# A change to a kernel

A Trainium2 kernel in Tile. Each change is traced through the code before it is run; then its result is given, and at the end why.

## The inputs

From the reference program:

~~~python
D_MODEL = 1024
BATCH = 1
SEQ = 1024
DEPTH = 1
N_MIXERS = 2
EPS = 1e-6
GDN_QK_HEADS = 8
GDN_V_HEADS = 16
GDN_HEAD_DIM = 128
GDN_CONV = 4
GDN_CHUNK = 64
GDN_QK_W = GDN_QK_HEADS * GDN_HEAD_DIM
GDN_V_W = GDN_V_HEADS * GDN_HEAD_DIM
GDN_CONV_W = 2 * GDN_QK_W + GDN_V_W
GDN_IN = GDN_CONV_W + GDN_V_W + 2 * GDN_V_HEADS
NSA_HEADS = 16
NSA_GROUPS = 4
NSA_HPG = NSA_HEADS // NSA_GROUPS
NSA_HEAD_DIM = 64
NSA_CMP_LEN = 32
NSA_CMP_STRIDE = 16
NSA_SLC_LEN = 64
NSA_TOP_K = 8
NSA_WINDOW = 512
NSA_QBLOCK = 128
NSA_Q_W = NSA_HEADS * NSA_HEAD_DIM
NSA_KV_W = NSA_GROUPS * NSA_HEAD_DIM
NSA_IN = 2 * NSA_Q_W + 6 * NSA_KV_W + 3 * NSA_HEADS
REL_BUCKETS = 32
REL_MAX_DIST = 128
NEG_INF = -1e30
kernel_name = 'hybrid_gdn_nsa_adaln'
_drawn_inputs = setup_inputs
def setup_inputs(seed: int = 0) -> dict:
    key = jax.random.key(seed)
    ks = jax.random.split(key, 20)
    n_a = (DEPTH + N_MIXERS - 1) // N_MIXERS
    n_b = DEPTH // N_MIXERS
    nrm = lambda k, shape, scale: jax.random.normal(k, shape, jnp.float32) * scale
    dt = jnp.exp(jax.random.uniform(ks[7], (n_a, GDN_V_HEADS), jnp.float32, math.log(1e-3), math.log(1e-1)))
    return {
        'x': nrm(ks[0], (BATCH, SEQ, D_MODEL), 1.0),
        'c': nrm(ks[1], (BATCH, D_MODEL), 1.0),
        'ada_w': nrm(ks[2], (DEPTH, D_MODEL, 3 * D_MODEL), D_MODEL ** -0.5),
        'ada_b': nrm(ks[3], (DEPTH, 3 * D_MODEL), 0.01),
        'norm_g': 1.0 + nrm(ks[4], (DEPTH, D_MODEL), 0.05),
        'gdn_w_in': nrm(ks[5], (n_a, D_MODEL, GDN_IN), D_MODEL ** -0.5),
        'gdn_conv_w': nrm(ks[6], (n_a, GDN_CONV, GDN_CONV_W), GDN_CONV ** -0.5),
        'gdn_a_log': jnp.log(jax.random.uniform(ks[8], (n_a, GDN_V_HEADS), jnp.float32, 1.0, 16.0)),
        'gdn_dt_bias': dt + jnp.log(-jnp.expm1(-dt)),
        'gdn_norm_w': 1.0 + nrm(ks[9], (n_a, GDN_HEAD_DIM), 0.05),
        'gdn_w_out': nrm(ks[10], (n_a, GDN_V_W, D_MODEL), GDN_V_W ** -0.5),
        'nsa_w_in': nrm(ks[11], (n_b, D_MODEL, NSA_IN), D_MODEL ** -0.5),
        'nsa_cmp_pos': nrm(ks[12], (n_b, 2, NSA_CMP_LEN, NSA_HEAD_DIM), 0.1),
        'nsa_cmp_w1': nrm(ks[13], (n_b, 2, NSA_CMP_LEN * NSA_HEAD_DIM, NSA_HEAD_DIM), (NSA_CMP_LEN * NSA_HEAD_DIM) ** -0.5),
        'nsa_cmp_w2': nrm(ks[14], (n_b, 2, NSA_HEAD_DIM, NSA_HEAD_DIM), NSA_HEAD_DIM ** -0.5),
        'nsa_w_out': nrm(ks[15], (n_b, NSA_Q_W, D_MODEL), NSA_Q_W ** -0.5),
        'rel_bias': nrm(ks[16], (REL_BUCKETS, NSA_HEADS), 0.5),
        'final_g': 1.0 + nrm(ks[17], (D_MODEL,), 0.05),
    }
def setup_inputs(seed=0):
    import zlib
    import numpy as np
    out = dict(_drawn_inputs(seed))
    spreads = {}
    factors = {'ada_b': 5.087}
    for name, (base, spread) in spreads.items():
        noise = np.random.default_rng([zlib.crc32(name.encode()), seed]).standard_normal(out[name].shape)
        drawn = base * np.exp(spread * noise) if base else spread * noise
        out[name] = jnp.asarray(drawn.astype(out[name].dtype))
    for name, factor in factors.items():
        out[name] = (out[name] * factor).astype(out[name].dtype)
    return out
~~~

## The kernel

This version passes the check below. Parts that the changes do not touch are left out, as marked.

~~~python
import itertools
from contextlib import ExitStack
import concourse.bass as bass
import concourse.tile as tile
from concourse import mybir
from concourse._compat import with_exitstack
from concourse.masks import make_identity
F32 = mybir.dt.float32
F32R = mybir.dt.float32r
BF16 = mybir.dt.bfloat16
AF = mybir.ActivationFunctionType
ALU = mybir.AluOpType
PSUM = bass.MemoryType.PSUM
DRAM = bass.MemoryType.DRAM
P = 128
EPS = 1e-6
NEG = -1e30
LAG = 4
NLAST = 3
START = 20000
D_R, D_V, D_S = 500, 600, 700
ON_PE = ()
EV_ACT = (0, 1, 3, 5, 7)
XB, WB = 8, 3
MM_HALF = 3 * 8
MM = 216
@with_exitstack
def gdn_layer(ctx: ExitStack, tc: tile.TileContext, x, c, ada_w, ada_b, norm_g, w_in, conv_w, a_log, dt_bias,
              norm_w, w_out, final_g, out):
    nc = tc.nc
    B, T, D = x.shape
    KT = D // P
    NT = T // P
    HQ = 8
    HV = 16
    NTAP = conv_w.shape[1]
    TH = 512
    NHALF = T // TH
    NCT = 32
# ... lines 40 to 43 left out
    dram = ctx.enter_context(tc.tile_pool(name="dram", bufs=1, space=DRAM))
    const = ctx.enter_context(tc.tile_pool(name="const", bufs=1))
    wpool = ctx.enter_context(tc.tile_pool(name="wpool", bufs=2))
    ident = const.tile([P, P], F32, name="ident")
    make_identity(nc, ident)
    ones = const.tile([P, P], F32, name="ones")
    nc.gpsimd.memset(ones, 1.0)
    neg_half = const.tile([P, 8], F32, name="neg_half")
    nc.gpsimd.memset(neg_half, -0.5)
    pos_half = const.tile([P, 8], F32, name="pos_half")
    nc.gpsimd.memset(pos_half, 0.5)
    eps_c = const.tile([P, 1], F32, name="eps_c")
    nc.gpsimd.memset(eps_c, EPS)
    act0 = const.tile([P, 1], F32, name="act0")
    nc.scalar.activation(act0, eps_c, AF.Silu)
    triu = const.tile([P, P], F32, name="triu")
    nc.gpsimd.affine_select(triu, ones, pattern=[[1, P]], compare_op=ALU.is_ge, fill=0.0, base=0,
                            channel_multiplier=-1)
    mask = const.tile([P, P], F32, name="mask")
    nc.vector.tensor_scalar(mask, triu, -1.0, -NEG, op0=ALU.add, op1=ALU.mult)
    cols = const.tile([P, 41], F32, name="cols")
    taps = const.tile([P, NTAP, NCT], F32, name="taps")
    scale_c = const.tile([P, KT], F32, name="scale_c")
    shift_c = const.tile([P, KT], F32, name="shift_c")
    normw_c = cols[:, 40:41]
    GS = [P, NT, HV]
    beta = const.tile(GS, F32, name="beta")
    ngc = const.tile(GS, F32, name="ngc")
    egc = const.tile(GS, F32, name="egc")
    negc = const.tile(GS, F32, name="negc")
    kdec = const.tile(GS, F32, name="kdec")
    gle = const.tile(GS, F32, name="gle")
    o_dram = dram.tile([HV, P, T], F32, name="o_dram")
    gc_dram = dram.tile([NT, HV, P], F32, name="gc_dram")
    gate_dram = dram.tile([KT, P], F32, name="gate_dram")
    sh = ExitStack()
    hpool = sh.enter_context(tc.tile_pool(name="hpool", bufs=1, side="right"))
    h_hi = hpool.tile([P, KT, T], F32R, name="h_hi")
    h_lo = hpool.tile([P, KT, T], F32R, name="h_lo")
    def split(raw, hi, lo):
        nc.scalar.copy(hi, raw)
        nc.gpsimd.tensor_tensor(lo, raw, hi.bitcast(F32), op=ALU.subtract)
    wv = w_in.rearrange("(k p) n -> p k n", p=P)
    def load_w(c0, m, pool, hi_tag="whi", lo_tag="wlo", bufs=2):
        hi = pool.tile([P, KT, P], F32R, name=hi_tag, tag=hi_tag, bufs=bufs)
        lo = pool.tile([P, KT, P], F32R, name=lo_tag, tag=lo_tag, bufs=bufs)
        for k4 in range(0, KT, 4):
            ks = slice(k4, k4 + 4)
            raw = wpool.tile([P, 4, P], F32, name="wraw", tag="wraw", bufs=3)
            nc.sync.dma_start(out=raw[:, :, :m], in_=wv[:, ks, c0:c0 + m])
            split(raw[:, :, :m], hi[:, ks, :m], lo[:, ks, :m])
        return hi, lo
    def project_k(w, m, half, ps, k):
        hi, lo = w
        s = slice(half * TH, (half + 1) * TH)
        nc.tensor.matmul(ps[:m], lhsT=hi[:, k, :m], rhs=h_hi[:, k, s], start=(k == 0), stop=False)
        nc.tensor.matmul(ps[:m], lhsT=hi[:, k, :m], rhs=h_lo[:, k, s], start=False, stop=False)
        nc.tensor.matmul(ps[:m], lhsT=lo[:, k, :m], rhs=h_hi[:, k, s], start=False, stop=(k == KT - 1))
    pp = ctx.enter_context(tc.tile_pool(name="pp", bufs=1, space=PSUM))
    nbuf = {"pj": 2, "tr": 2}
    banks = ["pj", "pj", "ks", "oq", "ts", "pot"]
    def bank(tag, shape=(P, TH)):
        return pp.tile(list(shape), F32, name=tag, tag=tag, bufs=nbuf.get(tag, 1))
    p0 = ExitStack()
    q0 = p0.enter_context(tc.tile_pool(name="q0", bufs=1))
    rows = q0.tile([41, P], F32, name="rows")
    nc.scalar.dma_start(out=rows[0:8], in_=c.rearrange("b (k p) -> (b k) p", p=P))
    nc.scalar.dma_start(out=rows[8:16], in_=norm_g.rearrange("b (k p) -> (b k) p", p=P))
    nc.scalar.dma_start(out=rows[16:40], in_=ada_b.rearrange("b (k p) -> (b k) p", p=P))
    nc.scalar.dma_start(out=rows[40:41], in_=norm_w)
    crow = q0.tile([P, P], F32, name="crow")
    nc.scalar.dma_start(out=crow, in_=conv_w.rearrange("j (k p) -> (j k) p", p=P))
    pt = bank("tr")
    nc.tensor.transpose(pt[:, :41], rows, ident[:41, :41])
    nc.scalar.copy(cols[:, 8:], pt[:, 8:41])
    nc.scalar.activation(cols[:, 0:8], pt[:, 0:8], AF.Silu)
    ptc = bank("tr", (P, P))
    nc.tensor.transpose(ptc, crow, ident)
    nc.scalar.copy(taps.rearrange("p j k -> p (j k)"), ptc)
    xT = q0.tile([P, KT, T], F32, name="xT")
    rstd = q0.tile([P, NT], F32, name="rstd")
    xts, diags = [], []
    av = ada_w.rearrange("(k p) (s i n) -> p k s i n", p=P, s=3, n=P)
    was, accss = {}, {}
    def x_load(t):
        xt = q0.tile([P, D], F32, name="xt", tag="xt", bufs=XB)
        nc.sync.dma_start(out=xt, in_=x[t * P:(t + 1) * P, :])
        xts.append(xt)
    def x_stat(t):
        r = rstd[:, t:t + 1]
        xn = q0.tile([P, D], BF16, name="xn", tag="xn", bufs=1)
        nc.scalar.activation(xn, xts[t], AF.Square, scale=D ** -0.5, accum_out=r)
        nc.gpsimd.tensor_tensor(r, r, eps_c, op=ALU.add)
        nc.gpsimd.tensor_tensor(r, r, neg_half[:, :1], op=ALU.pow)
        dg = q0.tile([P, P], F32, name="dg", tag="dg", bufs=4)
        nc.gpsimd.tensor_tensor(dg, ident, r.to_broadcast([P, P]), op=ALU.mult)
        diags.append(dg)
    def x_turn(t):
        for kk in range(2):
            px = bank(banks[(2 * t + kk) % 6], (P, 4, P))
            for j in range(4):
                nc.tensor.matmul(px[:, j], lhsT=xts[t][:, (4 * kk + j) * P:(4 * kk + j + 1) * P], rhs=diags[t],
                                 start=True, stop=True)
            if kk == 0 and t in EV_ACT:
                nc.scalar.copy(xT[:, 0:4, t * P:(t + 1) * P], px)
            else:
                nc.vector.tensor_copy(xT[:, 4 * kk:4 * kk + 4, t * P:(t + 1) * P], px)
    def ada_load(i):
        wa = q0.tile([P, KT, 2, P], F32, name="wa", tag="wa", bufs=WB)
        for s in range(2):
            nc.sync.dma_start(out=wa[:, :, s], in_=av[:, :, s, i])
        was[i] = wa
    def ada_slice(wa, accs, ks=range(KT)):
        for k in ks:
            if k == 0:
                nc.vector.tensor_scalar_mul(accs, wa[:, 0], cols[:, 0:1])
            else:
                nc.vector.scalar_tensor_tensor(accs, wa[:, k], cols[:, k:k + 1], accs, op0=ALU.mult, op1=ALU.add)
    def ada(i, ks=range(KT)):
        if i not in accss:
            accss[i] = q0.tile([P, 2, P], F32, name="accs", tag="accs", bufs=3)
        ada_slice(was[i], accss[i], ks)
    def modulate(i):
        pm = bank("tr")
        for s in range(2):
            if i in ON_PE:
                for k in range(KT):
                    nc.tensor.matmul(pm[:, s:s + 1], lhsT=was[i][:, k, s], rhs=cols[:, k:k + 1], start=(k == 0),
                                     stop=(k == KT - 1))
            else:
                nc.tensor.matmul(pm[:, s:s + 1], lhsT=accss[i][:, s], rhs=ones[:, 0:1], start=True, stop=True)
        nc.vector.tensor_tensor(shift_c[:, i:i + 1], pm[:, 0:1], cols[:, 16 + i:17 + i], op=ALU.add)
        nc.vector.tensor_scalar(scale_c[:, i:i + 1], pm[:, 1:2], cols[:, 24 + i:25 + i], 1.0, op0=ALU.add,
                                op1=ALU.add)
        nc.vector.tensor_tensor(scale_c[:, i:i + 1], scale_c[:, i:i + 1], cols[:, 8 + i:9 + i], op=ALU.mult)
        for hf in range(NHALF):
            s = slice(hf * TH, (hf + 1) * TH)
            nc.scalar.activation(xT[:, i, s], xT[:, i, s], AF.Identity, scale=scale_c[:, i:i + 1],
                                 bias=shift_c[:, i:i + 1])
            nc.scalar.copy(h_hi[:, i, s], xT[:, i, s])
            nc.gpsimd.tensor_tensor(h_lo[:, i, s], xT[:, i, s], h_hi[:, i, s].bitcast(F32), op=ALU.subtract)
    first = [(8 * P, P), (0, P), (BA0, 2 * HV)]
    w0, acc0 = [], []
    raw0 = []
    def first_w(j, load=False):
        c0, m = first[j]
        if load:
            raw = q0.tile([P, D], F32, name="w0raw", tag="xt", bufs=XB)[:, :KT * m].rearrange("p (k n) -> p k n", n=m)
            nc.sync.dma_start(out=raw, in_=wv[:, :, c0:c0 + m])
            raw0.append(raw)
            return
        hi, lo = [q0.tile([P, KT, m], F32R, name=f"w0{x}{j}") for x in ("hi", "lo")]
        split(raw0[j], hi, lo)
        w0.append((hi, lo))
    def first_project(i):
        if not acc0:
            acc0.extend([bank(banks[2 * j + hf]) for hf in range(NHALF)] for j in range(3))
        for hf in range(NHALF):
            for j in range(3):
                project_k(w0[j], first[j][1], hf, acc0[j][hf], i)
    with tc.manual_schedule(engines={nc.tensor.engine, nc.vector.engine, nc.scalar.engine, nc.gpsimd.engine}):
        for t in range(4):
            x_load(t)
        ada_load(0)
        for t in range(4, NT):
            x_load(t)
        first_w(0, True)
        ada_load(1)
        first_w(1, True)
        first_w(2, True)
        ada_load(2)
        for t in range(3):
            x_stat(t)
        for t in range(NT):
            x_turn(t)
            if t + 3 < NT:
                x_stat(t + 3)
            if 0 not in ON_PE and t >= 2:
                ada(0, range(2 * t - 4, min(2 * t - 2, KT)))
            if t >= 5:
                first_w(t - 5)
        modulate(0)
        if 1 not in ON_PE:
            ada(1)
        for i in range(KT):
            if i + 3 < KT:
                ada_load(i + 3)
            if i + 2 < KT and i + 2 not in ON_PE:
                ada(i + 2)
            if i + 1 < KT:
                modulate(i + 1)
            first_project(i)
    p0.close()
    cp = ctx.enter_context(tc.tile_pool(name="cp", bufs=2))
    TTs = [cp.tile([P, 4, 2, P], F32, name=f"TT{i}", bufs=1) for i in range(3)]
    for t in TTs:
        nc.gpsimd.memset(t, 0.0)
    TE = cp.tile([96, 8, 64], F32, name="TE", bufs=1)
    nc.gpsimd.memset(TE[0:64], 0.0)
    class Conv:
        def __init__(self, ct):
            self.ct, self.prev = ct, None
        def __call__(self, ps, dst, tag="xb", bufs=2):
            xb = cp.tile([P, TH + NTAP - 1], F32, name="xb", tag=tag, bufs=bufs)
# ... lines 248 to 254 left out
            for j in range(1, NTAP):
                nc.vector.scalar_tensor_tensor(dst, xb[:, j:j + TH], tp[:, j], dst, op0=ALU.mult, op1=ALU.add)
            nc.scalar.activation(dst, dst, AF.Silu)
            self.prev = xb
    def new_kq():
        return [cp.tile([P, 2, TH], F32, name="kq", tag="kq", bufs=4) for _ in range(NHALF)]
    kq0 = new_kq()
    for j, ct in ((0, 8), (1, 0)):
        cv = Conv(ct)
        for hf in range(NHALF):
            cv(acc0[j][hf], kq0[hf][:, j], tag="vtok", bufs=3)
    def project(w, m, half):
        ps = bank("pj")
        hi, lo = w
        sl = slice(half * TH, (half + 1) * TH)
        for k in range(KT):
            for n, (a, b) in enumerate(((hi, h_hi), (hi, h_lo), (lo, h_hi))):
                nc.tensor.matmul(ps[:m], lhsT=a[:, k, :m], rhs=b[:, k, sl], start=(k == 0 and n == 0),
                                 stop=(k == KT - 1 and n == 2))
                yield MM
        return ps
    def trans():
        return bank("tr", (P, 4, P))
    gt = cp.tile([P, 1024], F32, name="gt", tag="at", bufs=2)
# ... lines 279 to 284 left out
    ba = cp.tile([2 * HV, T], F32, name="ba", tag="ua", bufs=1)
    for hf in range(NHALF):
        nc.scalar.copy(ba[:, hf * TH:(hf + 1) * TH], acc0[2][hf][:2 * HV])
    pba = trans().rearrange("p a b -> p (a b)")[:, :256].rearrange("p (n c) -> p n c", c=2 * HV)
    for n in range(NT):
        nc.tensor.transpose(pba[:, n], ba[:, n * P:(n + 1) * P], ident[:2 * HV, :2 * HV])
    nc.scalar.activation(beta, pba[:, :, 0:HV], AF.Sigmoid)
    nc.vector.tensor_tensor(v3(yv), pba[:, :, HV:], dtb[:, None, :].to_broadcast(GS), op=ALU.add)
    nc.scalar.activation(u, yv, AF.Abs)
    nc.scalar.activation(u, u, AF.Exp, scale=-1.0)
# ... lines 295 to 315 left out
    nc.vector.tensor_scalar_mul(negc, egc, -1.0)
    nc.vector.tensor_tensor(kdec, v3(pgc[:, 1]), ngc, op=ALU.add)
    nc.scalar.activation(kdec, kdec, AF.Exp)
    def proj_kq(gi, kq):
        for j, ct in ((0, 8 + gi), (1, gi)):
            w = load_w(ct * P, P, wpool)
            cv = Conv(ct)
            for hf in range(NHALF):
                if j == 0:
                    kq.append(cp.tile([P, 2, TH], F32, name="kq", tag="kq", bufs=4))
                ps = yield from project(w, P, hf)
                cv(ps, kq[hf][:, j])
    class Group:
        pass
    def stage_a(gi, G):
        kq, h0 = G.kq, 2 * gi
        G.em, G.ktok, G.rinv, G.oeps, G.brk, G.bkd, G.TT = [], [], [], [], [], [], []
        ats = []
        D1 = dram.tile([16, P, 32], F32, name="D1", tag="D1", bufs=2)
        D2 = dram.tile([16, 4, 16, 2, 32], F32, name="D2", tag="D2", bufs=2)
        em = cp.tile([P, NT, 2, P], F32, name="em", tag="em", bufs=2)
# ... lines 337 to 343 left out
        for hf in range(NHALF):
            n0 = 4 * hf
            ssk = cp.tile([P, 4], F32, name="ssk", tag="ssk")
            ssq = cp.tile([P, 4], F32, name="ssq", tag="ssq")
            ktok = cp.tile([P, 4, P], F32, name="ktok", tag="ktok", bufs=4)
# ... lines 349 to 362 left out
            rinv = cp.tile([P, 4], F32, name="rinv", tag="rinv", bufs=4)
            nc.gpsimd.tensor_tensor(rinv, ssk, pos_half[:, :4], op=ALU.pow)
            nc.vector.reciprocal(ssk, ssk)
            oeps = cp.tile([P, 4], F32, name="oeps", tag="oeps", bufs=4)
            nc.vector.tensor_scalar(oeps, ssq, EPS, EPS * P, op0=ALU.add, op1=ALU.mult)
            brk = cp.tile([P, 4, 2], F32, name="brk", tag="brk", bufs=4)
            nc.vector.tensor_tensor(brk, beta[:, n0:n0 + 4, h0:h0 + 2], ssk[:, :, None].to_broadcast([P, 4, 2]),
                                    op=ALU.mult)
            bkd = cp.tile([P, 4, 2], F32, name="bkd", tag="bkd", bufs=4)
# ... lines 372 to 375 left out
        for hf in range(NHALF):
            em, brk = G.em[hf], G.brk[hf]
            at = cp.tile([P, 8, P], F32, name="at", tag="at", bufs=2)
# ... lines 379 to 392 left out
        ua = cp.tile([P, 32, 32], F32, name="ua", tag="ua", bufs=1)
# ... lines 394 to 396 left out
        tb = cp.tile([P, 16, 32], F32, name="tb", tag="tb", bufs=1)
        tm = cp.tile([P, 136], F32, name="tm", tag="tm", bufs=1)
# ... lines 399 to 402 left out
        for j in range(31):
            mm, ln = j // 2 + 1, 31 - j
            tmv = tm[:, :mm * ln].rearrange("p (m l) -> p m l", l=ln)
            nc.vector.tensor_tensor(tmv, tb[:, :mm, j:j + 1].to_broadcast([P, mm, ln]),
                                    ua[:, j:j + 1, j + 1:].to_broadcast([P, mm, ln]), op=ALU.mult)
            nc.vector.tensor_tensor(tb[:, :mm, j + 1:], tb[:, :mm, j + 1:], tmv, op=ALU.subtract)
        for p in range(2):
            nc.sync.dma_start(out=D2[:, :, :, p, :].rearrange("u b m i -> (u b) m i"), in_=tb[64 * p:64 * p + 64])
        yield 0, 40000
        for hf in range(NHALF):
            TT = TTs[(2 * gi + hf) % 3]
            G.TT.append(TT)
            at = ats[hf]
            tt = TT.rearrange("p n h c -> p (n h) c")
            us = slice(8 * hf, 8 * hf + 8)
            for b in range(4):
                bs = slice(32 * b, 32 * b + 32)
                nc.sync.dma_start(out=tt[bs, :, bs], in_=D2[us, b].rearrange("u m p i -> (m p) u i"))
            nc.vector.transpose(TE[0:32, :, 0:32], tt[0:32, :, 0:32])
            nc.vector.transpose(TE[32:64, :, 32:64], tt[32:64, :, 32:64])
            nc.vector.transpose(TE[64:96, :, 0:32], tt[64:96, :, 64:96])
            v8 = lambda t: t.rearrange("p a (b c) -> p (a b) c", c=64)
            pa = v8(trans())
            for u in range(8):
                nc.tensor.matmul(pa[32:64, u, :32], lhsT=at[0:32, u, 32:64], rhs=TE[0:32, u, 0:32], start=True,
                                 stop=True)
                nc.tensor.matmul(pa[96:128, u, :32], lhsT=at[64:96, u, 96:128], rhs=TE[64:96, u, 0:32], start=True,
                                 stop=True, tile_position=(64, 96))
            yield 400, 1000
            pn = cp.tile([P, 8, 32], F32, name="pn", tag="pn2", bufs=1)
            nc.scalar.mul(pn[32:64], pa[32:64, :, :32], -1.0)
            nc.vector.tensor_scalar_mul(pn[96:128], pa[96:128, :, :32], -1.0)
            px = v8(trans())
            for u in range(8):
                nc.tensor.matmul(px[0:32, u, :32], lhsT=pn[32:64, u], rhs=tt[32:64, u, 32:64], start=True, stop=True)
                nc.tensor.matmul(px[64:96, u, :32], lhsT=pn[96:128, u], rhs=tt[96:128, u, 96:128], start=True,
                                 stop=True, tile_position=(96, 64))
                nc.tensor.matmul(px[32:64, u, :32], lhsT=tt[32:64, u, 32:64], rhs=pn[32:64, u], start=True, stop=True)
            yield 1000, 1200
            nc.vector.tensor_copy(tt[0:32, :, 32:64], px[0:32, :, :32])
            nc.vector.tensor_copy(tt[64:96, :, 96:128], px[64:96, :, :32])
            nc.scalar.copy(TE[32:64, :, 0:32], px[32:64, :, :32])
            pb = v8(trans())
            for u in range(8):
                nc.tensor.matmul(pb[64:128, u], lhsT=at[0:64, u, 64:128], rhs=TE[0:64, u], start=True, stop=True)
            yield 430, 1000
            pn2 = cp.tile([P, 8, 64], F32, name="pn2", tag="pn2", bufs=1)
            nc.scalar.mul(pn2[64:128], pb[64:128], -1.0)
            pc = v8(trans())
            for u in range(8):
                nc.tensor.matmul(pc[0:64, u], lhsT=pn2[64:128, u], rhs=tt[64:128, u, 64:128], start=True, stop=True)
            nc.vector.tensor_copy(tt[0:64, :, 64:128], pc[0:64])
            yield 430, 1000
    def values(gi, G, more):
        G.vtok = []
        def turn(vT, h, hf):
            pv = trans()
            for j in range(4):
                nc.tensor.transpose(pv[:, j], vT[:, j * P:(j + 1) * P], ident)
            nc.vector.tensor_tensor(G.vtok[hf][:, :, h], pv, G.rinv[hf][:, :, None].to_broadcast([P, 4, P]),
                                    op=ALU.mult)
        last = None
        for h in range(2):
            ct = 16 + 2 * gi + h
            w = load_w(ct * P, P, wpool)
            cv = Conv(ct)
            for hf in range(NHALF):
                if h == 0:
                    G.vtok.append(cp.tile([P, 4, 2, P], F32, name="vtok", tag="vtok", bufs=3))
                ps = yield from project(w, P, hf)
                vT = cp.tile([P, TH], F32, name="vT", tag="vT")
                cv(ps, vT)
                if last is not None:
                    turn(*last)
                    yield 430
                last = (vT, h, hf)
        for n, cost in enumerate(more if more is not None else []):
            if n == MM_HALF:
                turn(*last)
                last = None
                yield 430
            yield cost
        if last is not None:
            turn(*last)
            yield 430
    def out_gate(gi, G):
        G.gated = [0, 0]
        G.sz = [cp.tile([P, 2, TH], F32, name="sz", tag="sz") for _ in range(NHALF)]
        w = [load_w(Z0 + (2 * gi + h) * P, P, wpool) for h in range(2)]
        for hf, h in ((0, 0), (0, 1), (1, 1), (1, 0)):
            ps = yield from project(w[h], P, hf)
            nc.scalar.activation(G.sz[hf][:, h], ps, AF.Silu)
            G.gated[hf] += 1
    def scan(gi, G):
        h0 = 2 * gi
        st = cp.tile([P, 2, P], F32, name="st", tag="st", bufs=1)
        late = []
        def finish(n, o):
            hf, j = divmod(n, 4)
            pot = bank("pot", (P, 2, P))
            for h in range(2):
                nc.tensor.transpose(pot[:, h], o[:, h], ident)
            oT = cp.tile([P, 2, P], F32, name="oT", tag="oT")
            nc.scalar.mul(oT, pot, normw_c)
            nc.gpsimd.tensor_tensor(oT, oT, G.sz[hf][:, :, j * P:(j + 1) * P], op=ALU.mult)
            nc.sync.dma_start(out=o_dram[h0:h0 + 2, :, n * P:(n + 1) * P].rearrange("h e t -> e h t"), in_=oT)
        def can_finish():
            return getattr(G, "gated", [0, 0])[late[0][0] // 4] == 2
        def second(n, po, vh, o):
# ... lines 512 to 518 left out
            sso = cp.tile([P, 2], F32, name="sso", tag="sso")
            junk = cp.tile([P, P], BF16, name="junk", tag="junk", bufs=1)
# ... lines 521 to 527 left out
        for n in range(NT):
# ... lines 529 to 537 left out
            if n > 0:
                nc.tensor.matmul(pks[:, 0], lhsT=kq[:, 0, js], rhs=st, start=True, stop=True)
                r = cp.tile([P, 2, P], F32, name="r", tag="r", bufs=1)
# ... lines 541 to 546 left out
                if n < NT - 1:
                    sg = cp.tile([P, 2, P], F32, name="sg", tag="sg", bufs=1)
# ... lines 549 to 553 left out
            o = cp.tile([P, 2, P], F32, name="o", tag="o", bufs=LAG + 2)
            vh = cp.tile([P, 2, P], F32, name="vh", tag="vh")
# ... lines 556 to 558 left out
            if n < NT - 1:
                vd = cp.tile([P, 2, P], F32, name="vd", tag="vd")
# ... lines 561 to 576 left out
        second(*pend)
        yield 430, 6000
        while late:
            if can_finish():
                finish(*late.pop(0))
            yield 215, 2500
    def residual_gate():
        gate_c = const.tile([P, KT], F32, name="gate_c")
        pgt = trans()
        for i in range(KT):
            wa = cp.tile([P, KT, P], F32, name="wag", tag="at", bufs=2)
            nc.sync.dma_start(out=wa, in_=av[:, :, 2, i])
            accs = cp.tile([P, P], F32, name="accg", tag="pn2", bufs=1)
            ada_slice(wa, accs)
            yield 0, 5000
            nc.tensor.matmul(pgt[:, 0, i:i + 1], lhsT=accs, rhs=ones[:, 0:1], start=True, stop=True)
            yield 100, 0
        nc.vector.tensor_tensor(gate_c, pgt[:, 0, :KT], cols[:, 32:40], op=ALU.add)
        yield 0, 1000
        nc.tensor.transpose(pgt[:KT, 1], gate_c, ident)
        yield 100, 0
        gate_r = cp.tile([KT, P], F32, name="gate_r", tag="pn2", bufs=1)
        nc.scalar.copy(gate_r, pgt[:KT, 1])
        nc.sync.dma_start(out=gate_dram, in_=gate_r)
    def drive(streams, filler, start=0):
        now = 0
        ready = [[start, st] for st in streams]
        fill = itertools.chain(*filler)
        while ready:
            for e in ready:
                if e[0] <= now:
                    try:
                        cost, delay = next(e[1])
                        now += cost
                        e[0] = now + delay
                    except StopIteration:
                        ready.remove(e)
                    break
            else:
                nxt = min(e[0] for e in ready)
                cost = next(fill, None)
                now = nxt if cost is None else now + cost
        for _ in fill:
            pass
    with tc.manual_schedule(engines={nc.tensor.engine}):
        Gs = [Group() for _ in range(HQ)]
        Gs[0].kq = kq0
        for gi in range(-1, HQ):
            streams, filler = [], []
            if gi >= 0:
                streams.append(scan(gi, Gs[gi]))
                if gi > 0:
                    filler.append(out_gate(gi, Gs[gi]))
            if gi + 1 < HQ:
                streams.append(stage_a(gi + 1, Gs[gi + 1]))
                more = None
                if gi + 2 < HQ:
                    Gs[gi + 2].kq = []
                    more = proj_kq(gi + 2, Gs[gi + 2].kq)
                if gi < 0:
                    filler += [more, values(0, Gs[0], None), out_gate(0, Gs[0])]
                else:
                    filler.append(values(gi + 1, Gs[gi + 1], more))
            if gi == HQ - 1:
                streams.append(residual_gate())
            drive(streams, filler, start=START if gi < 0 else 0)
    sh.close()
    p3 = ctx.enter_context(tc.tile_pool(name="p3", bufs=2, side="right"))
    fg = p3.tile([P, D], F32, name="fg", tag="fg", bufs=1)
    nc.sync.dma_start(out=fg, in_=final_g[None, :].to_broadcast([P, D]))
    gate_b = p3.tile([P, D], F32, name="gate_b", tag="gate_b", bufs=1)
    nc.sync.dma_start(out=gate_b, in_=gate_dram.rearrange("k p -> (k p)")[None, :].to_broadcast([P, D]))
    banks = ["pj", "pj", "tr", "tr", "ks", "oq", "ts", "pot"]
    def load_wo(kt, pool, hi_tag="whi", lo_tag="wlo", bufs=2):
        whi = pool.tile([P, D], F32R, name="wohi", tag=hi_tag, bufs=bufs)
        wlo = pool.tile([P, D], F32R, name="wolo", tag=lo_tag, bufs=bufs)
        for hf in range(2):
            s = slice(hf * TH, (hf + 1) * TH)
            raw = wpool.tile([P, TH], F32, name="woraw", tag="wraw", bufs=3)
            nc.sync.dma_start(out=raw, in_=w_out[kt * P:(kt + 1) * P, s])
            split(raw, whi[:, s], wlo[:, s])
        return whi, wlo
    def load_g(kt, tg, hi_tag, lo_tag, pool, bh, bl):
        src = cp.tile([P, TH], F32, name="gsrc", tag="vT")
        nc.sync.dma_start(out=src, in_=o_dram[kt, :, tg * TH:(tg + 1) * TH])
        ghi = pool.tile([P, TH], F32R, name="ghi", tag=hi_tag, bufs=bh)
        glo = pool.tile([P, TH], F32R, name="glo", tag=lo_tag, bufs=bl)
        nc.scalar.copy(ghi, src)
        nc.vector.tensor_tensor(glo, src, ghi.bitcast(F32), op=ALU.subtract)
        return ghi, glo
    def out_product(acc, t, kt, hf, gw, ww):
        (ghi, glo), (whi, wlo) = gw, ww
        ts, s = slice(t * P, (t + 1) * P), slice(hf * TH, (hf + 1) * TH)
        for n, (a, b) in enumerate(((ghi, whi), (ghi, wlo), (glo, whi))):
            nc.tensor.matmul(acc[t][hf], lhsT=a[:, ts], rhs=b[:, s], start=(kt == 0 and n == 0),
                             stop=(kt == HV - 1 and n == 2))
    wlast = None
    for tg in range(2):
        acc = [[bank(banks[2 * t + hf]) for hf in range(2)] for t in range(4)]
        for kt in range(HV - NLAST):
            ww = load_wo(kt, wpool)
            gw = load_g(kt, tg, "ktok", "vtok", cp, 4, 3)
            for t in range(4):
                for hf in range(2):
                    out_product(acc, t, kt, hf, gw, ww)
        last = range(HV - NLAST, HV)
        if wlast is None:
            wlast = [load_wo(kt, p3, "wh", "wl", NLAST) for kt in last]
        glast = [load_g(kt, tg, "gh", "gl", p3, NLAST, NLAST) for kt in last]
        for t in range(4):
            rs = slice((tg * 4 + t) * P, (tg * 4 + t + 1) * P)
            xr = p3.tile([P, D], F32, name="xr", tag="xr")
            nc.sync.dma_start(out=xr, in_=x[rs, :])
            yt = p3.tile([P, D], F32, name="yt", tag="yt")
            ss = p3.tile([P, 2], F32, name="ss", tag="ss")
# ... lines 692 to 705 left out
_INS = ["x", "c", "ada_w", "ada_b", "norm_g", "gdn_w_in", "gdn_conv_w", "gdn_a_log", "gdn_dt_bias", "gdn_norm_w",
        "gdn_w_out", "final_g"]
def kernel(**inputs):
# ... lines 709 to 713 left out
    for name in _INS:
        a = np.ascontiguousarray(inputs[name])
        arrays[f"in_{name}"] = a
        args.append(nc.dram_tensor(f"in_{name}", a.shape, mybir.dt.from_np(a.dtype), kind="ExternalInput").ap())
    args.append(nc.dram_tensor("out_0", inputs["x"].shape, F32, kind="ExternalOutput").ap())
# ... lines 719 to 723 left out
~~~

## The check

Each version is built for the chip and then run in the instruction-level simulator with its race detector on. The run must end, and the outputs must be finite and agree with the reference within bounds. A version can fail by a data race, a semaphore race, a deadlock, NaN or inf, wrong values, a read of memory that it has not written, or a refusal by the build. The simulator fills memory that was never written with NaN and refuses most reads of bytes that still belong to an earlier tile. Tile gives a tile its slot at its first write; tiles of one tag take their slots in the order in which the code first writes them, while other ready work may be reordered; a deadlock over slots is found when the kernel is built.

## Change 1, to the kernel above

~~~diff
--- before.py
+++ after.py
@@ -17,10 +17,16 @@
 NEG = -1e30
 LAG = 4
 NLAST = 3
-START = 20000
+START = 15000
+NOG = 0
+LEV1 = True
 D_R, D_V, D_S = 500, 600, 700
-ON_PE = ()
-EV_ACT = (0, 1, 3, 5, 7)
+ON_PE = (0,)
+NW2, NW3 = 0, 0
+PRE = (2, 5)
+SC_ACT = ()
+WA0 = 7
+EV_ACT = (0, 1, 3, 5)
 XB, WB = 8, 3
 MM_HALF = 3 * 8
 MM = 216
@@ -54,8 +60,6 @@
     nc.gpsimd.memset(pos_half, 0.5)
     eps_c = const.tile([P, 1], F32, name="eps_c")
     nc.gpsimd.memset(eps_c, EPS)
-    act0 = const.tile([P, 1], F32, name="act0")
-    nc.scalar.activation(act0, eps_c, AF.Silu)
     triu = const.tile([P, P], F32, name="triu")
     nc.gpsimd.affine_select(triu, ones, pattern=[[1, P]], compare_op=ALU.is_ge, fill=0.0, base=0,
                             channel_multiplier=-1)
@@ -84,7 +88,10 @@
         nc.scalar.copy(hi, raw)
         nc.gpsimd.tensor_tensor(lo, raw, hi.bitcast(F32), op=ALU.subtract)
     wv = w_in.rearrange("(k p) n -> p k n", p=P)
+    ahead = {}
     def load_w(c0, m, pool, hi_tag="whi", lo_tag="wlo", bufs=2):
+        if c0 in ahead:
+            return ahead.pop(c0)
         hi = pool.tile([P, KT, P], F32R, name=hi_tag, tag=hi_tag, bufs=bufs)
         lo = pool.tile([P, KT, P], F32R, name=lo_tag, tag=lo_tag, bufs=bufs)
         for k4 in range(0, KT, 4):
@@ -113,18 +120,23 @@
     nc.scalar.dma_start(out=rows[40:41], in_=norm_w)
     crow = q0.tile([P, P], F32, name="crow")
     nc.scalar.dma_start(out=crow, in_=conv_w.rearrange("j (k p) -> (j k) p", p=P))
-    pt = bank("tr")
-    nc.tensor.transpose(pt[:, :41], rows, ident[:41, :41])
-    nc.scalar.copy(cols[:, 8:], pt[:, 8:41])
-    nc.scalar.activation(cols[:, 0:8], pt[:, 0:8], AF.Silu)
-    ptc = bank("tr", (P, P))
-    nc.tensor.transpose(ptc, crow, ident)
-    nc.scalar.copy(taps.rearrange("p j k -> p (j k)"), ptc)
+    def columns():
+        pt = bank("tr")
+        nc.tensor.transpose(pt[:, :41], rows, ident[:41, :41])
+        nc.scalar.copy(cols[:, 8:], pt[:, 8:41])
+        nc.scalar.activation(cols[:, 0:8], pt[:, 0:8], AF.Silu)
+        ptc = bank("tr", (P, P))
+        nc.tensor.transpose(ptc, crow, ident)
+        nc.scalar.copy(taps.rearrange("p j k -> p (j k)"), ptc)
     xT = q0.tile([P, KT, T], F32, name="xT")
     rstd = q0.tile([P, NT], F32, name="rstd")
-    xts, diags = [], []
+    xts = []
     av = ada_w.rearrange("(k p) (s i n) -> p k s i n", p=P, s=3, n=P)
     was, accss = {}, {}
+    def keep_warm(n):
+        warm = bank("tr")
+        for _ in range(n):
+            nc.tensor.matmul(warm[:, :P], lhsT=ones, rhs=ident, start=True, stop=True)
     def x_load(t):
         xt = q0.tile([P, D], F32, name="xt", tag="xt", bufs=XB)
         nc.sync.dma_start(out=xt, in_=x[t * P:(t + 1) * P, :])
@@ -135,15 +147,16 @@
         nc.scalar.activation(xn, xts[t], AF.Square, scale=D ** -0.5, accum_out=r)
         nc.gpsimd.tensor_tensor(r, r, eps_c, op=ALU.add)
         nc.gpsimd.tensor_tensor(r, r, neg_half[:, :1], op=ALU.pow)
-        dg = q0.tile([P, P], F32, name="dg", tag="dg", bufs=4)
-        nc.gpsimd.tensor_tensor(dg, ident, r.to_broadcast([P, P]), op=ALU.mult)
-        diags.append(dg)
+    def x_scale(t):
+        if t in SC_ACT:
+            nc.scalar.mul(xts[t], xts[t], rstd[:, t:t + 1])
+        else:
+            nc.vector.tensor_scalar_mul(xts[t], xts[t], rstd[:, t:t + 1])
     def x_turn(t):
         for kk in range(2):
             px = bank(banks[(2 * t + kk) % 6], (P, 4, P))
             for j in range(4):
-                nc.tensor.matmul(px[:, j], lhsT=xts[t][:, (4 * kk + j) * P:(4 * kk + j + 1) * P], rhs=diags[t],
-                                 start=True, stop=True)
+                nc.tensor.transpose(px[:, j], xts[t][:, (4 * kk + j) * P:(4 * kk + j + 1) * P], ident)
             if kk == 0 and t in EV_ACT:
                 nc.scalar.copy(xT[:, 0:4, t * P:(t + 1) * P], px)
             else:
@@ -155,13 +168,16 @@
         was[i] = wa
     def ada_slice(wa, accs, ks=range(KT)):
         for k in ks:
-            if k == 0:
-                nc.vector.tensor_scalar_mul(accs, wa[:, 0], cols[:, 0:1])
+            a = accs[:, k % 2]
+            if k < 2:
+                nc.vector.tensor_scalar_mul(a, wa[:, k], cols[:, k:k + 1])
             else:
-                nc.vector.scalar_tensor_tensor(accs, wa[:, k], cols[:, k:k + 1], accs, op0=ALU.mult, op1=ALU.add)
+                nc.vector.scalar_tensor_tensor(a, wa[:, k], cols[:, k:k + 1], a, op0=ALU.mult, op1=ALU.add)
+        if KT - 1 in ks:
+            nc.vector.tensor_tensor(accs[:, 0], accs[:, 0], accs[:, 1], op=ALU.add)
     def ada(i, ks=range(KT)):
         if i not in accss:
-            accss[i] = q0.tile([P, 2, P], F32, name="accs", tag="accs", bufs=3)
+            accss[i] = q0.tile([P, 2, 2, P], F32, name="accs", tag="accs", bufs=3)
         ada_slice(was[i], accss[i], ks)
     def modulate(i):
         pm = bank("tr")
@@ -171,7 +187,7 @@
                     nc.tensor.matmul(pm[:, s:s + 1], lhsT=was[i][:, k, s], rhs=cols[:, k:k + 1], start=(k == 0),
                                      stop=(k == KT - 1))
             else:
-                nc.tensor.matmul(pm[:, s:s + 1], lhsT=accss[i][:, s], rhs=ones[:, 0:1], start=True, stop=True)
+                nc.tensor.matmul(pm[:, s:s + 1], lhsT=accss[i][:, 0, s], rhs=ones[:, 0:1], start=True, stop=True)
         nc.vector.tensor_tensor(shift_c[:, i:i + 1], pm[:, 0:1], cols[:, 16 + i:17 + i], op=ALU.add)
         nc.vector.tensor_scalar(scale_c[:, i:i + 1], pm[:, 1:2], cols[:, 24 + i:25 + i], 1.0, op0=ALU.add,
                                 op1=ALU.add)
@@ -195,44 +211,63 @@
         hi, lo = [q0.tile([P, KT, m], F32R, name=f"w0{x}{j}") for x in ("hi", "lo")]
         split(raw0[j], hi, lo)
         w0.append((hi, lo))
-    def first_project(i):
+    def first_project(i, hfs):
         if not acc0:
             acc0.extend([bank(banks[2 * j + hf]) for hf in range(NHALF)] for j in range(3))
-        for hf in range(NHALF):
-            for j in range(3):
+        for hf in hfs:
+            for j in (2, 0, 1):
                 project_k(w0[j], first[j][1], hf, acc0[j][hf], i)
     with tc.manual_schedule(engines={nc.tensor.engine, nc.vector.engine, nc.scalar.engine, nc.gpsimd.engine}):
-        for t in range(4):
+        act0 = q0.tile([P, 1], F32, name="act0")
+        nc.scalar.activation(act0, eps_c, AF.Silu)
+        keep_warm(18)
+        for t in range(NT):
             x_load(t)
-        ada_load(0)
-        for t in range(4, NT):
-            x_load(t)
-        first_w(0, True)
+            if t == WA0:
+                ada_load(0)
+        for j in range(2):
+            first_w(j, True)
         ada_load(1)
-        first_w(1, True)
         first_w(2, True)
         ada_load(2)
         for t in range(3):
             x_stat(t)
+        x_scale(0)
         for t in range(NT):
+            if t + 1 < NT:
+                x_scale(t + 1)
+            if t == NT - 1:
+                first_w(0)
             x_turn(t)
+            if t == 0:
+                columns()
             if t + 3 < NT:
                 x_stat(t + 3)
-            if 0 not in ON_PE and t >= 2:
-                ada(0, range(2 * t - 4, min(2 * t - 2, KT)))
-            if t >= 5:
-                first_w(t - 5)
+            if 0 not in ON_PE and t >= 6:
+                ada(0, range(4 * t - 24, 4 * t - 20))
+        first_w(1)
         modulate(0)
-        if 1 not in ON_PE:
-            ada(1)
+        keep_warm(NW2)
+        first_w(2)
+        for i in (1, 2):
+            if i not in ON_PE:
+                ada(i)
+        if 1 in ON_PE:
+            modulate(1)
+            keep_warm(NW3)
         for i in range(KT):
             if i + 3 < KT:
                 ada_load(i + 3)
-            if i + 2 < KT and i + 2 not in ON_PE:
+            if i > 0 and i + 2 < KT and i + 2 not in ON_PE:
                 ada(i + 2)
-            if i + 1 < KT:
+            if i == 0:
+                first_project(0, [0])
+            if i + 1 < KT and (i > 0 or 1 not in ON_PE):
                 modulate(i + 1)
-            first_project(i)
+            first_project(i, [1] if i == 0 else [0, 1])
+            if i in PRE:
+                c0 = (9, 1)[PRE.index(i)] * P
+                ahead[c0] = load_w(c0, P, wpool)
     p0.close()
     cp = ctx.enter_context(tc.tile_pool(name="cp", bufs=2))
     TTs = [cp.tile([P, 4, 2, P], F32, name=f"TT{i}", bufs=1) for i in range(3)]
@@ -258,11 +293,6 @@
             self.prev = xb
     def new_kq():
         return [cp.tile([P, 2, TH], F32, name="kq", tag="kq", bufs=4) for _ in range(NHALF)]
-    kq0 = new_kq()
-    for j, ct in ((0, 8), (1, 0)):
-        cv = Conv(ct)
-        for hf in range(NHALF):
-            cv(acc0[j][hf], kq0[hf][:, j], tag="vtok", bufs=3)
     def project(w, m, half):
         ps = bank("pj")
         hi, lo = w
@@ -288,7 +318,6 @@
     pba = trans().rearrange("p a b -> p (a b)")[:, :256].rearrange("p (n c) -> p n c", c=2 * HV)
     for n in range(NT):
         nc.tensor.transpose(pba[:, n], ba[:, n * P:(n + 1) * P], ident[:2 * HV, :2 * HV])
-    nc.scalar.activation(beta, pba[:, :, 0:HV], AF.Sigmoid)
     nc.vector.tensor_tensor(v3(yv), pba[:, :, HV:], dtb[:, None, :].to_broadcast(GS), op=ALU.add)
     nc.scalar.activation(u, yv, AF.Abs)
     nc.scalar.activation(u, u, AF.Exp, scale=-1.0)
@@ -316,6 +345,12 @@
     nc.vector.tensor_scalar_mul(negc, egc, -1.0)
     nc.vector.tensor_tensor(kdec, v3(pgc[:, 1]), ngc, op=ALU.add)
     nc.scalar.activation(kdec, kdec, AF.Exp)
+    nc.scalar.activation(beta, pba[:, :, 0:HV], AF.Sigmoid)
+    kq0 = new_kq()
+    for j, ct in ((0, 8), (1, 0)):
+        cv = Conv(ct)
+        for hf in range(NHALF):
+            cv(acc0[j][hf], kq0[hf][:, j], tag="vtok", bufs=3)
     def proj_kq(gi, kq):
         for j, ct in ((0, 8 + gi), (1, gi)):
             w = load_w(ct * P, P, wpool)
@@ -409,50 +444,54 @@
         for p in range(2):
             nc.sync.dma_start(out=D2[:, :, :, p, :].rearrange("u b m i -> (u b) m i"), in_=tb[64 * p:64 * p + 64])
         yield 0, 40000
-        for hf in range(NHALF):
-            TT = TTs[(2 * gi + hf) % 3]
-            G.TT.append(TT)
-            at = ats[hf]
-            tt = TT.rearrange("p n h c -> p (n h) c")
-            us = slice(8 * hf, 8 * hf + 8)
-            for b in range(4):
-                bs = slice(32 * b, 32 * b + 32)
-                nc.sync.dma_start(out=tt[bs, :, bs], in_=D2[us, b].rearrange("u m p i -> (m p) u i"))
-            nc.vector.transpose(TE[0:32, :, 0:32], tt[0:32, :, 0:32])
-            nc.vector.transpose(TE[32:64, :, 32:64], tt[32:64, :, 32:64])
-            nc.vector.transpose(TE[64:96, :, 0:32], tt[64:96, :, 64:96])
-            v8 = lambda t: t.rearrange("p a (b c) -> p (a b) c", c=64)
-            pa = v8(trans())
-            for u in range(8):
-                nc.tensor.matmul(pa[32:64, u, :32], lhsT=at[0:32, u, 32:64], rhs=TE[0:32, u, 0:32], start=True,
-                                 stop=True)
-                nc.tensor.matmul(pa[96:128, u, :32], lhsT=at[64:96, u, 96:128], rhs=TE[64:96, u, 0:32], start=True,
-                                 stop=True, tile_position=(64, 96))
-            yield 400, 1000
-            pn = cp.tile([P, 8, 32], F32, name="pn", tag="pn2", bufs=1)
-            nc.scalar.mul(pn[32:64], pa[32:64, :, :32], -1.0)
-            nc.vector.tensor_scalar_mul(pn[96:128], pa[96:128, :, :32], -1.0)
-            px = v8(trans())
-            for u in range(8):
-                nc.tensor.matmul(px[0:32, u, :32], lhsT=pn[32:64, u], rhs=tt[32:64, u, 32:64], start=True, stop=True)
-                nc.tensor.matmul(px[64:96, u, :32], lhsT=pn[96:128, u], rhs=tt[96:128, u, 96:128], start=True,
-                                 stop=True, tile_position=(96, 64))
-                nc.tensor.matmul(px[32:64, u, :32], lhsT=tt[32:64, u, 32:64], rhs=pn[32:64, u], start=True, stop=True)
-            yield 1000, 1200
-            nc.vector.tensor_copy(tt[0:32, :, 32:64], px[0:32, :, :32])
-            nc.vector.tensor_copy(tt[64:96, :, 96:128], px[64:96, :, :32])
-            nc.scalar.copy(TE[32:64, :, 0:32], px[32:64, :, :32])
-            pb = v8(trans())
-            for u in range(8):
-                nc.tensor.matmul(pb[64:128, u], lhsT=at[0:64, u, 64:128], rhs=TE[0:64, u], start=True, stop=True)
-            yield 430, 1000
-            pn2 = cp.tile([P, 8, 64], F32, name="pn2", tag="pn2", bufs=1)
-            nc.scalar.mul(pn2[64:128], pb[64:128], -1.0)
-            pc = v8(trans())
-            for u in range(8):
-                nc.tensor.matmul(pc[0:64, u], lhsT=pn2[64:128, u], rhs=tt[64:128, u, 64:128], start=True, stop=True)
-            nc.vector.tensor_copy(tt[0:64, :, 64:128], pc[0:64])
-            yield 430, 1000
+        G.ats, G.D2 = ats, D2
+        yield from levels(gi, G, 0)
+        if not LEV1:
+            yield from levels(gi, G, 1)
+    def levels(gi, G, hf):
+        TT = TTs[(2 * gi + hf) % 3]
+        G.TT.append(TT)
+        at = G.ats[hf]
+        tt = TT.rearrange("p n h c -> p (n h) c")
+        us = slice(8 * hf, 8 * hf + 8)
+        for b in range(4):
+            bs = slice(32 * b, 32 * b + 32)
+            nc.sync.dma_start(out=tt[bs, :, bs], in_=G.D2[us, b].rearrange("u m p i -> (m p) u i"))
+        nc.vector.transpose(TE[0:32, :, 0:32], tt[0:32, :, 0:32])
+        nc.vector.transpose(TE[32:64, :, 32:64], tt[32:64, :, 32:64])
+        nc.vector.transpose(TE[64:96, :, 0:32], tt[64:96, :, 64:96])
+        v8 = lambda t: t.rearrange("p a (b c) -> p (a b) c", c=64)
+        pa = v8(trans())
+        for u in range(8):
+            nc.tensor.matmul(pa[32:64, u, :32], lhsT=at[0:32, u, 32:64], rhs=TE[0:32, u, 0:32], start=True,
+                             stop=True)
+            nc.tensor.matmul(pa[96:128, u, :32], lhsT=at[64:96, u, 96:128], rhs=TE[64:96, u, 0:32], start=True,
+                             stop=True, tile_position=(64, 96))
+        yield 400, 1000
+        pn = cp.tile([P, 8, 32], F32, name="pn", tag="pn2", bufs=1)
+        nc.scalar.mul(pn[32:64], pa[32:64, :, :32], -1.0)
+        nc.vector.tensor_scalar_mul(pn[96:128], pa[96:128, :, :32], -1.0)
+        px = v8(trans())
+        for u in range(8):
+            nc.tensor.matmul(px[0:32, u, :32], lhsT=pn[32:64, u], rhs=tt[32:64, u, 32:64], start=True, stop=True)
+            nc.tensor.matmul(px[64:96, u, :32], lhsT=pn[96:128, u], rhs=tt[96:128, u, 96:128], start=True,
+                             stop=True, tile_position=(96, 64))
+            nc.tensor.matmul(px[32:64, u, :32], lhsT=tt[32:64, u, 32:64], rhs=pn[32:64, u], start=True, stop=True)
+        yield 1000, 1200
+        nc.vector.tensor_copy(tt[0:32, :, 32:64], px[0:32, :, :32])
+        nc.vector.tensor_copy(tt[64:96, :, 96:128], px[64:96, :, :32])
+        nc.scalar.copy(TE[32:64, :, 0:32], px[32:64, :, :32])
+        pb = v8(trans())
+        for u in range(8):
+            nc.tensor.matmul(pb[64:128, u], lhsT=at[0:64, u, 64:128], rhs=TE[0:64, u], start=True, stop=True)
+        yield 430, 1000
+        pn2 = cp.tile([P, 8, 64], F32, name="pn2", tag="pn2", bufs=1)
+        nc.scalar.mul(pn2[64:128], pb[64:128], -1.0)
+        pc = v8(trans())
+        for u in range(8):
+            nc.tensor.matmul(pc[0:64, u], lhsT=pn2[64:128, u], rhs=tt[64:128, u, 64:128], start=True, stop=True)
+        nc.vector.tensor_copy(tt[0:64, :, 64:128], pc[0:64])
+        yield 430, 1000
     def values(gi, G, more):
         G.vtok = []
         def turn(vT, h, hf):
@@ -586,10 +625,10 @@
         for i in range(KT):
             wa = cp.tile([P, KT, P], F32, name="wag", tag="at", bufs=2)
             nc.sync.dma_start(out=wa, in_=av[:, :, 2, i])
-            accs = cp.tile([P, P], F32, name="accg", tag="pn2", bufs=1)
+            accs = cp.tile([P, 2, P], F32, name="accg", tag="pn2", bufs=1)
             ada_slice(wa, accs)
             yield 0, 5000
-            nc.tensor.matmul(pgt[:, 0, i:i + 1], lhsT=accs, rhs=ones[:, 0:1], start=True, stop=True)
+            nc.tensor.matmul(pgt[:, 0, i:i + 1], lhsT=accs[:, 0], rhs=ones[:, 0:1], start=True, stop=True)
             yield 100, 0
         nc.vector.tensor_tensor(gate_c, pgt[:, 0, :KT], cols[:, 32:40], op=ALU.add)
         yield 0, 1000
@@ -621,12 +660,15 @@
     with tc.manual_schedule(engines={nc.tensor.engine}):
         Gs = [Group() for _ in range(HQ)]
         Gs[0].kq = kq0
+        gates = {}
         for gi in range(-1, HQ):
             streams, filler = [], []
             if gi >= 0:
+                if LEV1:
+                    streams.append(levels(gi, Gs[gi], 1))
                 streams.append(scan(gi, Gs[gi]))
                 if gi > 0:
-                    filler.append(out_gate(gi, Gs[gi]))
+                    filler.append(gates.pop(gi, None) or out_gate(gi, Gs[gi]))
             if gi + 1 < HQ:
                 streams.append(stage_a(gi + 1, Gs[gi + 1]))
                 more = None
@@ -637,6 +679,9 @@
                     filler += [more, values(0, Gs[0], None), out_gate(0, Gs[0])]
                 else:
                     filler.append(values(gi + 1, Gs[gi + 1], more))
+            if gi == HQ - 2:
+                gates[gi + 1] = out_gate(gi + 1, Gs[gi + 1])
+                filler.append(itertools.islice(gates[gi + 1], NOG))
             if gi == HQ - 1:
                 streams.append(residual_gate())
             drive(streams, filler, start=START if gi < 0 else 0)
@@ -685,7 +730,7 @@
         glast = [load_g(kt, tg, "gh", "gl", p3, NLAST, NLAST) for kt in last]
         for t in range(4):
             rs = slice((tg * 4 + t) * P, (tg * 4 + t + 1) * P)
-            xr = p3.tile([P, D], F32, name="xr", tag="xr")
+            xr = cp.tile([P, D], F32, name="xr", tag="kq", bufs=4)
             nc.sync.dma_start(out=xr, in_=x[rs, :])
             yt = p3.tile([P, D], F32, name="yt", tag="yt")
             ss = p3.tile([P, 2], F32, name="ss", tag="ss")
~~~

### Trace

1. The diff, in its order.
   - Constants: `START = 15000`, `LEV1 = True`, `NOG = 0`, `ON_PE = (0,)`, `PRE = (2, 5)`, `WA0 = 7`.
   - `act0` moves from `const` to `q0`, inside the manual schedule.
   - `load_w` may return a pair from `ahead`.
   - `columns()` wraps the transposes that fill `cols` and `taps` (PSUM tag `tr`).
   - `keep_warm` writes a `tr` bank that nobody reads.
   - The diagonal tiles go: `x_scale` scales `xts[t]` in place and `x_turn` transposes.
   - `ada_slice` keeps two partial sums; `accs` becomes `[P, 2, 2, P]`.
   - `first_project` takes halves, and the manual block is reordered with two early weight loads.
   - The `kq0` convolutions and the Sigmoid into `beta` move later.
   - `stage_a` loses its second level pass to a generator `levels` (tags `tr`, `pn2`; `TE`; `TTs`).
   - `accg` becomes `[P, 2, P]`, still tag `pn2`.
   - The drive loop adds `levels(gi, Gs[gi], 1)` as first stream, plus `gates`.
   - `xr` moves to tag `kq`.

2. Does the in-place scale overtake the statistic? `x_stat(0..2)` come first, then `x_scale(0)`. At t=0 the order is `x_scale(1)`, `x_turn(0)`, `columns()`, `x_stat(3)`. `x_stat(7)` is at t=4, `x_scale(7)` at t=6. Square reads each tile before it is scaled, and `rstd` is final by then. The values are right.

3. Are `cols` and `taps` written before use? `columns()` is traced at t=0. The first readers are `modulate(0)` and `ada(1)`, after the t loop. They are.

4. Can the `xt` slots block? XB is 8; `w0raw` for j=0 takes `xts[0]`'s slot, free after `x_turn(0)`. `first_w(0)` is traced before `x_turn(7)` and needs only that slot, so no cycle forms. `wa` has three slots: `ada_load(3)` reuses `was[0]`, whose PE reads sit in `modulate(0)`, traced earlier.

5. Is the split sum right? Even k go to `accs[:, 0]`, odd k to `accs[:, 1]`; k=0 and k=1 initialise. At k=7 the halves are added. For `accg` `[P, 2, P]`, `wa[:, k]` is `[P, P]`, matching `accs[:, k % 2]`. Its 1024 bytes are below the 2048 of `pn2`.

6. Does `ahead` return the right weights? Keys are 9·128 and 1·128, which `proj_kq(1)` asks for with gi=1: `8 + gi` and `gi`. That is `more` at gi=-1, the first filler. Two pairs fill both `whi` slots, and they are consumed first.

7. The moved convolutions read `acc0` banks (`pj`, `ks`, `oq`, `ts`, `pot`), held longer; the gate computation uses `tr`. `pba` now stays live until the Sigmoid, beside `pgc`: two `tr` slots. Lines 295 to 315 are left out, so any further `tr` use there cannot be judged.

8. `TTs` under `LEV1`: in drive gi, scan reads index 2gi and later 2gi+1, `levels(gi, ., 1)` writes 2gi+1, and `stage_a(gi+1)` writes 2gi+2, all modulo 3. These are three different tiles. `TE` is shared, but `stage_a` waits on `yield 0, 40000` before its own levels, long after the first stream ends. Is `G.TT[1]` ready for scan's fifth chunk? The last `tt` write is in the fourth step, at about 5000 on the drive clock; three full chunks with delays of 500, 600 and 700 take about 5400 beside the costs. The margin is plausible, though scan's yields are left out.

9. `at` has two slots. `stage_a(gi+1)` writes its second `at` into the slot of `G.ats[1]`, which `levels(gi, ., 1)` still reads in `pb`. That write would wait on PE work. Whether PE work queued earlier needs the new tile depends on lines left out of `stage_a`; this stays open.

10. Who now shares `pn2`, `bufs=1`? In `levels`, `pn` and `pn2`; in `residual_gate`, `accg` and `gate_r`. Before the change, both level passes ended in the preceding drive, so in drive 7 `residual_gate` had the tag alone. Now drive 7 has streams `levels(7, ., 1)`, `scan(7)`, `residual_gate()`, all ready at 0.

11. Running `drive` at gi=7:
   - now=0: `levels` runs its first step: DMAs, transposes, `pa`. It yields `400, 1000`; now=400, next due at 1400.
   - `scan` is due at 0 and runs a step of unseen cost.
   - `residual_gate` is still due at 0. If now is below 1400 it runs: DMA into `wa`, then `ada_slice(wa, accs)` first-writes `accg`, taking the only `pn2` slot. It yields `0, 5000`, so its next step is past 5400.
   - At 1400 `levels` is first in the list: `nc.scalar.mul(pn[32:64], ...)` first-writes `pn`, tag `pn2`, and the `px` matmuls reading `pn` are traced on PE.
   - Only past 5400 comes `nc.tensor.matmul(pgt[:, 0, i:i + 1], lhsT=accs[:, 0], ...)`, the last reader of `accg`.

12. Is there a way out? The drive runs under `manual_schedule` for `nc.tensor.engine`, so PE keeps the traced order: `px` before the `pgt` matmul. `px` waits for `pn`; `pn` waits for the `pn2` slot; the slot is free only after the `pgt` matmul reads `accg`; that matmul stands behind `px` on PE. First writes within a tag follow code order, so `pn` cannot go ahead of `accg`. The cycle closes.

13. Does it hang on scan's unseen cost? Suppose scan used 1000 or more, so that `levels` took its second step first. Then `accg` follows `pn`. `levels` steps three and four fall due at about 3600 and 5030 plus slippage; step four first-writes the tile `pn2` and traces `pc`, which reads it. The `pgt` matmul is due at least 5000 after `accg`, thus past 6400. `pc` then stands before it on PE and waits the same way. The escape needs a large, unlikely slip.

14. Remaining: `islice(..., 0)` starts nothing; `xr` is 4096 bytes, exactly a `kq` slot; `gates.pop(7)` hands over an unstarted generator.

15. Weighing: the values and moved reads hold up where visible. Step 9 is possible; steps 10 to 13 give a slot cycle in the last drive by the traced order alone. The forecast is a deadlock over the single `pn2` slot, met when the kernel is built.

Verdict before the run: it deadlocks (chance of passing: 8 in 100).

### Result

The version deadlocked.

~~~text
DeadlockException: Deadlock detected!
Tile xr_10337 (needed by I-10338, InstDMACopy from kernel.py::734) is waiting for a slot of tag 'kq' of pool 'cp' (bufs=4); all of that tag's slots are held by kq_7943, kq_7989, xr_10267, xr_10302.
Tile wohi_9699 (needed by I-9703, InstTensorCopy from kernel.py::88) is waiting for a slot of tag 'whi' of pool 'wpool' (bufs=2); all of that tag's slots are held by whi_9123, whi_9133.
Tile woraw_9745 (needed by I-9746, InstDMACopy from kernel.py::701) is waiting for a slot of tag 'wraw' of pool 'wpool' (bufs=3); all of that tag's slots are held by woraw_9701, woraw_9705, woraw_9741.
Tile gsrc_9829 (needed by I-9830, InstDMACopy from kernel.py::706) is waiting for a slot of tag 'vT' of pool 'cp' (bufs=2); all of that tag's slots are held by gsrc_9749, gsrc_9789.
Tile pn_9145 (needed by I-9146, InstActivation from kernel.py::472) is waiting for a slot of tag 'pn2' of pool 'cp' (bufs=1); all of that tag's slots are held by accg_9111.
Tile ghi_9791 (needed by I-9793, InstTensorCopy from kernel.py::709) is waiting for a slot of tag 'ktok' of pool 'cp' (bufs=4); all of that tag's slots are held by ghi_9711, ghi_9751, ktok_8165, ktok_8307.
Tile glo_9752 (needed by I-9754, InstTensorTensor from kernel.py::710) is waiting for a slot of tag 'vtok' of pool 'cp' (bufs=3); all of that tag's slots are held by glo_9712, vtok_8795, vtok_8844.
Tile wag_9295 (needed by I-9296, InstDMACopy from kernel.py::627) is waiting for a slot of tag 'at' of pool 'cp' (bufs=2); all of that tag's slots are held by at_8463, wag_9235.
If the tiles on a line above must be live at the same time, raise bufs= for their tag or give some of them another tag.
  line 764, in kernel: with tile.TileContext(nc) as tc:
~~~

## Trying a fix

Steps 10 to 12 of the trace found it: pn_9145 waits for the one pn2 slot, held by accg_9111. A repair can take accg off that tag. Tag tb has room, and its last printed use comes before drive 7; the other lines likely follow from this block.

~~~diff
--- before.py
+++ after.py
@@ -626,5 +626,5 @@
             wa = cp.tile([P, KT, P], F32, name="wag", tag="at", bufs=2)
             nc.sync.dma_start(out=wa, in_=av[:, :, 2, i])
-            accs = cp.tile([P, 2, P], F32, name="accg", tag="pn2", bufs=1)
+            accs = cp.tile([P, 2, P], F32, name="accg", tag="tb", bufs=1)
             ada_slice(wa, accs)
             yield 0, 5000
~~~

With accg in tb, pn waits only for work traced before it, and each accg waits for the pgt matmul already traced. The 1024 bytes fit in tb's 2048, so no space is added; gate_r follows about 40000 later and may keep pn2. The remaining risk is a hidden fault: scan may read TTs before levels has written them, or left-out lines may race. The trace's margin makes that less likely. Chance of passing: 83 in 100.

The patched version passed the check.

The run bears out the cause: with `accg` in `tb` the build ends and every check holds, though nothing ran on a chip. The patch cures the fault and gives up nothing of the change. `gate_r` could keep `pn2`. "each `accg` waits for the `pgt` matmul" fails for the first, which waits on `tb`'s own last use, the `D2` DMAs and whatever left-out lines read it.

## Why change 1 failed

Tiles of one tag are first written in code order, by the rule given with the check, and PE keeps its traced order by the code's `manual_schedule`. A tile must therefore not wait for a slot that only a PE read behind its own PE readers frees. In the original kernel both level passes ran inside `stage_a`, one drive before `residual_gate`, so the two never shared the tag at one time.

On a chip. The build stops while the instructions are being ordered, so no program exists and nothing reaches a chip.

The trace in hindsight. The forecast was right. Steps 10 to 12 decided it. The message's holder and waiter settle the doubt of step 13: `levels` did not take its second step first. Step 9's `at` doubt came to nothing: `wag_9235`, which the code writes after every `at` tile, has its slot, so no `at` tile was left waiting, and the patched version keeps that overlap and passes. It also leaves the traced order as it was, so step 8's margin for the fifth chunk is borne out by correct values, and step 7's doubt about further `tr` use brought no fault. Step 7 was wrong to put `ts` and `pot` among the banks that the moved convolutions read and hold longer: `for j, ct in ((0, 8), (1, 0))` reads only `acc0[0]` and `acc0[1]`, in `pj`, `ks` and `oq`, while `acc0[2]`, in `ts` and `pot`, is read by the copies into `ba`, which did not move. Steps 7, 8, 9, 11 and 13 leaned on left-out lines.

To carry over. When a generator is moved so that it runs beside another in one drive, list the tags that both write, with their slots. For each, check whether one generator can yield while it holds a slot that the other's next tile needs, so that the fixed-order instruction that frees the slot comes behind a reader of that next tile.
